# A change to a kernel

A Trainium2 kernel in raw Bass. Each change is traced through the code before it is run; then its result is given, and at the end why.

## The inputs

From the reference program:

~~~python
D_MODEL = 1024
BATCH = 1
SEQ = 256
DEPTH = 1
CTX_LEN = 256
GRID_W = 64
D_FOURIER = D_MODEL // 2
FOURIER_GROUPS = 4
FOURIER_GROUP_DIM = D_FOURIER // FOURIER_GROUPS
D_REC = D_MODEL - D_FOURIER
REC_HEADS = 4
REC_HEAD_DIM = D_REC // REC_HEADS
CHUNK = 64
SUB_CHUNK = 16
N_EXPERTS = 16
EC_CAPACITY_FACTOR = 2
D_EXPERT = 2816
NORM_EPS = 1e-6
D_IN = D_FOURIER + 5 * D_REC
N_ADA = 6
HEAD_DIM = 64
N_ATTN_HEADS = (D_MODEL // 2) // HEAD_DIM
ATTN_WIDTH = N_ATTN_HEADS * HEAD_DIM
MOBA_BLOCK = 256
MOBA_TOPK = 3
Q_CHUNK = 128
SGU_WIDTH = D_MODEL // 2
N_SGU_GROUPS = 8
SGU_GROUP_DIM = SGU_WIDTH // N_SGU_GROUPS
SGU_CHUNK = 128
D_FF = 4 * D_MODEL
N_MOD = 6
IN_WIDTH = 3 * ATTN_WIDTH + 2 * SGU_WIDTH + 2 * D_MODEL
EPS = 1e-6
_first_inputs = second_inputs
_narrow_inputs = second_inputs
DEPTH_3 = 2
N_ATT_HEADS = 8
ATT_WIDTH = N_ATT_HEADS * HEAD_DIM
N_CONV_GROUPS = 8
CONV_WIDTH = 512
MIX_WIDTH = ATT_WIDTH + CONV_WIDTH
IN_COLS = 4 * ATT_WIDTH + 4 * CONV_WIDTH
def setup_inputs(seed=0):
    out = dict(first_inputs(seed))
    for name, value in second_inputs(seed + 1).items():
        if name != "x":
            out[name + "_2"] = value
    for name, value in third_inputs(seed + 2).items():
        if name != "x":
            out[name + "_3"] = value
    return out
def setup_inputs(seed=0):
    import zlib
    import numpy as np
    out = dict(_drawn_inputs(seed))
    spreads = {}
    factors = {'ctx': 2.885,
     'c_ctx': 3.389,
     'g_mix': 4.074,
     'lb_logits': 3.625,
     'g_rec': 7.449,
     'g_ffn': 3.747,
     'b_ada_3': 8.0,
     'pre_norm_g_3': 7.95,
     'rel_bias_3': 8.0,
     'post_norm_g_3': 8.0}
    for name, (base, spread) in spreads.items():
        noise = np.random.default_rng([zlib.crc32(name.encode()), seed]).standard_normal(out[name].shape)
        drawn = base * np.exp(spread * noise) if base else spread * noise
        out[name] = jnp.asarray(drawn.astype(out[name].dtype))
    for name, factor in factors.items():
        out[name] = (out[name] * factor).astype(out[name].dtype)
    return out
~~~

## The kernel

This version passes the check below. Parts that the changes do not touch are left out, as marked.

~~~python
from contextlib import ExitStack
import numpy as np
import concourse.bass as bass
from concourse import mybir
F32 = mybir.dt.float32
F32R = mybir.dt.float32r
I32 = mybir.dt.int32
ALU = mybir.AluOpType
ACT = mybir.ActivationFunctionType
AX_X = mybir.AxisListType.X
P = 128
T = 256
NT = T // P
D = 1024
KD = D // P
EPS = 1e-6
HEADS = 4
EXPERTS = 16
SLOTS = 2 * T // EXPERTS
F_EXP = 2816
CG = 4
FJ = F_EXP // CG
FC = F_EXP // P
ATT = 8
FF = 4096
LAYERS3 = 2
NEG = -1e30
WCOL = 384
UNIT = KD * WCOL
RING = 4
HI = 4
ADA_PASS = 3072
ADA_J = ADA_PASS // CG
EXP_UNITS = 24
LEVELS = 8
VECTORS = [("c", 8), ("c_ctx", 8), ("c_2", 8), ("c_3", 8), ("b_ada", 48), ("g_mix", 8), ("lb_logits", 16),
           ("g_rec", 4), ("g_ffn", 8), ("g_final", 8), ("b_ada_2", 48), ("g_mix_2", 8), ("g_ffn_2", 8),
           ("g_final_2", 8), ("b_ada_3", 48), ("pre_norm_g_3", 16), ("post_norm_g_3", 16), ("conv_w_3", 24)]
VCOL = {}
# ... lines 40 to 43 left out
NVEC = _at
CONSTS = [("ident", 128), ("ones", 128), ("dft_feat", 256), ("dft_cos", 512), ("dft_sin", 512),
          ("causal", 512), ("tri", 128), ("slots", 32), ("levels", LEVELS * 128)]
CCOL = {}
# ... lines 48 to 51 left out
NCONST = _at
def constants():
    out = np.zeros((P, NCONST), np.float32)
    def put(name, a):
        at, k = CCOL[name]
        out[:, at:at + k] = np.asarray(a).reshape(P, k)
# ... lines 58 to 82 left out
    count = sum(((n <= w // 2) & (n % d == 0)).astype(int) for w, d in ((128, 1), (512, 4), (2048, 16)))
# ... lines 84 to 87 left out
BROW_EVERY = 3
QKV = 4 + 4 + 2
class Plan:
    def __init__(self):
        self.n = 0
        self.ready = {}
        self.fill = [0] * RING
        self.blocks = 0
        self.inner = 0
        self.splits = []
    def unit(self, dmas=1):
        u = self.n
        self.n += 1
        self.fill[u % RING] += 16 * dmas
        self.ready[u] = self.fill[u % RING]
        return u
    def block(self, u, last, **kw):
        b = self.blocks
        self.blocks += 1
        return dict(u=u, b=b, last=last, done=self.step(u, last), **kw)
    def step(self, u, last):
        if last:
            return "unit_used", u + 1
        self.inner += 1
        return "block_done", self.inner
    def split(self, u, col, w, done=None):
        self.splits.append(dict(u=u, col=col, w=w, done=done))
        return len(self.splits) - 1
# ... lines 116 to 136 left out
def shares(units):
    n = sum(len(g["items"]) for g in units) - QKV
    return [((n + ATT - 1 - h) // ATT - 1, 1) for h in range(ATT)]
def out_by(units, n):
    return 1 + max(it["b"] for g in units for it in g["items"] if it["n"] <= n < it["n"] + (2 if it["turned"] else 1))
def build(nc, inp, scratch, out):
# ... lines 143 to 145 left out
    def ada_after(i):
        if i < KD:
            ada[1].append(plan.unit())
# ... lines 149 to 189 left out
    with ctx:
        sems = {}
        def S(name):
            if name not in sems:
                sems[name] = ctx.enter_context(nc.semaphore(name))
            return sems[name]
        w_ready = [S(f"w_ready{i}") for i in range(RING)]
        def sb(name, shape, dt=F32):
            return ctx.enter_context(nc.sbuf_tensor(name, shape, dt))[:]
        with nc.sbuf_tensor("ring", [P, RING, UNIT], F32) as ring_t:
            ring = ring_t[:]
        ring_lo = sb("ring_lo", [P, RING, UNIT], F32R)
        w_hi = sb("w_hi", [P, HI, KD, P], F32R)
        X = sb("X", [P, KD, T])
        vec = sb("vec", [P, NVEC])
        const = sb("const", [P, NCONST])
        conds = sb("conds", [P, KD, 32])
        rows = sb("rows", [P, 2, ADA_J // 2])
        mod = sb("mod", [P, 6, 24])
        modc = sb("modc", [P, 24])
        scl = sb("scl", [P, 8, 8])
        rs = sb("rs", [P, HEADS * T])
        small = sb("small", [P, 64])
        WR = sb("WR", [P, KD, EXPERTS])
        def arena_parts(name, at, n):
            with nc.sbuf_tensor(name + "_before", [P, at], F32):
                with nc.sbuf_tensor(name, [P, n], F32R) as part:
                    return part[:]
        x_parts = arena_parts("x_parts", 2 * 1024, 4 * 1024)
        ctx_parts = arena_parts("ctx_parts", 6 * 1024, 4 * 1024)
        ff_parts = arena_parts("ff_parts", 8 * 1024, 16 * 1024)
        arena = sb("arena", [P, 26 * 1024])
        ps = ctx.enter_context(nc.psum_tensor("ps", [P, 8, 512], F32))
        def ar(at, *shape):
            n = 1
            for s in shape:
                n *= s
            a = arena[:, at:at + n]
            if len(shape) == 2:
                a = a.rearrange("p (a b) -> p a b", a=shape[0])
            if len(shape) == 3:
                a = a.rearrange("p (a b c) -> p a b c", a=shape[0], b=shape[1])
            return a
        def C(name):
            at, k = CCOL[name]
            return const[:, at:at + k]
        ident, ones = C("ident"), C("ones")
        def V(name, n=0, k=1):
            return vec[:, VCOL[name] + n:VCOL[name] + n + k]
        K1 = 1024
        SQ = ar(0, KD, T)
        XN = ar(2 * K1, KD, T)
        H = ar(4 * K1, KD, T)
        CTX = ar(6 * K1, KD, T)
        HC = ar(8 * K1, KD, T)
        FG = ar(10 * K1, 8, T)
        KG = ar(12 * K1, 8, T)
        FGC = ar(14 * K1, 8, T)
        KGC = ar(16 * K1, 8, T)
        U = ar(18 * K1, HEADS, T)
        Q = ar(19 * K1, HEADS, T)
        VT = ar(20 * K1, NT, 512)
        VC = ar(21 * K1, NT, 512)
        SG = ar(22 * K1, HEADS, T)
        TA = ar(23 * K1, 1024)
        TB = ar(24 * K1, 512)
        TAC = ar(8 * K1, 1024)
        TBC = ar(9 * K1, 512)
        DFT = ar(2 * K1, NT, HEADS, T)
        QG = ar(0, 8, T)
        AT = ar(6 * K1, NT, HEADS, T)
        KT = ar(8 * K1, NT, 8, P)
        S0 = ar(14 * K1, 8, P)
        ROOTS = ar(0, NT * HEADS, P)
        CAT = ar(4 * K1, KD, T)
        Z = ar(18 * K1, HEADS, T)
        WF = ar(24 * K1 + 512, HEADS, P)
        HTOK = ar(6 * K1, NT, D)
        XS = ar(8 * K1, KD, EXPERTS * SLOTS)
        PG = ar(16 * K1, NT, EXPERTS, CG * SLOTS)
        SEL = ar(1 * K1, NT, EXPERTS, SLOTS)
        PGT = ar(12 * K1, EXPERTS, T)
        SIL = ar(16 * K1, 2, FJ // 2)
        HID = ar(17 * K1, FJ)
        HIDT = ar(18 * K1, FC, SLOTS)
        YE = ar(19 * K1, 256)
        XCUR = ar(19 * K1 + 256, KD, SLOTS)
        PGCUR = ar(19 * K1 + 512, T)
        MOE = ar(2 * K1, KD, T)
        AFFT = ar(21 * K1, T)
        WORK = ar(21 * K1 + 256, T)
        MASK = ar(21 * K1 + 512, T)
        POS = ar(21 * K1 + 768, T)
        AFF = ar(22 * K1, NT, EXPERTS)
        POST = ar(22 * K1 + 32, NT, EXPERTS)
        ONE = ar(22 * K1 + 256, T)
        RELB = ar(23 * K1, ATT, P)
        OFFS = ar(24 * K1, 512)
        REL = ar(22 * K1, ATT)
        BROW = ar(25 * K1, 2, 512)
        QA = ar(6 * K1, 4, T)
        KA = ar(7 * K1, 4, T)
        VA = ar(8 * K1, NT, 512)
        UA = ar(9 * K1, 4, T)
        VS = ar(10 * K1, NT, 512)
        GA = ar(11 * K1, KD, T)
        GB = ar(13 * K1, KD, T)
        SC = ar(15 * K1, 2, 512)
        PT = ar(16 * K1, 2, 512)
        AO = ar(17 * K1, 4, T)
        SGO = ar(18 * K1, 4, T)
        VSN = ar(19 * K1, NT, 512)
        WS = ar(20 * K1, ATT, P)
        GS = ar(21 * K1, 512)
        BS = ar(21 * K1 + 512, 4, P)
        MG = H
        HFF = ar(8 * K1, FF // P, T)
        HQ = ar(9 * K1, 4, T)
        CU = ar(10 * K1, 4, T)
        CB = ar(11 * K1, 4, T)
        CC = ar(12 * K1, 4, T)
        CS = ar(13 * K1, 4, T)
        ZP = ar(22 * K1, 4, T + 2)
        BIAS = ar(18 * K1, ATT, NT * T)
        MIX3 = ar(15 * K1, KD, T)
        CAT3 = ar(24 * K1, KD, T)
        X_HI = x_parts[:, 0:2 * K1].rearrange("p (k t) -> p k t", k=KD)
        X_LO = x_parts[:, 2 * K1:4 * K1].rearrange("p (k t) -> p k t", k=KD)
        C_HI = ctx_parts[:, 0:2 * K1].rearrange("p (k t) -> p k t", k=KD)
        C_LO = ctx_parts[:, 2 * K1:4 * K1].rearrange("p (k t) -> p k t", k=KD)
        FF_LO = ff_parts[:, 0:8 * K1].rearrange("p (k t) -> p k t", k=FF // P)
        FF_HI = ff_parts[:, 8 * K1:16 * K1].rearrange("p (k t) -> p k t", k=FF // P)
        def slot(u, *shape, of=ring):
            n = 1
            for s in shape:
                n *= s
            a = of[:, u % RING, 0:n]
            if len(shape) == 2:
                return a.rearrange("p (a b) -> p a b", a=shape[0])
            if len(shape) == 3:
                return a.rearrange("p (a b c) -> p a b c", a=shape[0], b=shape[1])
            return a
        def gate_selection(eng, t):
            full = [P, EXPERTS, CG, SLOTS]
            eng.tensor_tensor(PG[:, t, :, :].rearrange("p e (j s) -> p e j s", j=CG),
                              SEL[:, t, :, :].unsqueeze(2).broadcast_to(full),
                              AFF[:, t, :].unsqueeze(2).unsqueeze(3).broadcast_to(full),
                              ALU.mult).then_inc(S(f"gated{t}"), 1)
        block = ctx.enter_context(nc.Block())
        @block.sync
        def _(sp):
            def load(u, dst, src):
                if u >= RING:
                    sp.wait_ge(S("unit_used"), u - RING + 1)
                sp.dma_start(dst, src).then_inc(w_ready[u % RING], 16)
            def load_ada(p, which=range(KD)):
                w, h = [(inp["w_ada"][0], 0), (inp["w_ada"][0], 1), (inp["w_ada_2"][0], 0),
                        (inp["w_ada_2"][0], 1), (inp["w_ada_3"][0], 0), (inp["w_ada_3"][1], 0)][p]
                for kc in which:
                    u = ada[p][kc]
                    load(u, slot(u, ADA_PASS), w[kc * P:(kc + 1) * P, h * ADA_PASS:(h + 1) * ADA_PASS])
            def load_dense(units, w, after=lambda i: None):
                view = w.rearrange("(k p) n -> p k n", p=P)
                for i, g in enumerate(units):
                    load(g["u"], slot(g["u"], KD, g["w"]), view[:, :, g["c0"]:g["c0"] + g["w"]])
                    after(i)
# ... lines 356 to 362 left out
            def after_in1(i):
                if i < KD:
                    load_ada(1, [i])
                if i == 2:
                    sp.dma_start(const[:, 2 * P:], inp["const"][:, 2 * P:]).then_inc(S("const_in"), 16)
                    sp.dma_start(WF, inp["w_fourier"][0].rearrange("g c d -> c g d")).then_inc(S("late_in"), 16)
                    sp.dma_start(WR[:], inp["w_router"][0].rearrange("(k p) e -> p k e", p=P)).then_inc(S("late_in"), 16)
# ... lines 370 to 398 left out
            load_dense(out2, inp["w_out_2"][0])
            load_dense(ff1, inp["w_ff1_2"][0])
            v = inp["w_ff2_2"][0].rearrange("(b k p) n -> b p k n", b=FF // D, p=P)
            for g in ff2:
                for b, u in enumerate(g["us"]):
                    load(u, slot(u, KD, g["w"]), v[b, :, :, g["c0"]:g["c0"] + g["w"]])
            for l in range(LAYERS3):
                load_dense(in3[l], inp["w_in_3"][l])
                load_dense(out3[l], inp["w_out_3"][l])
            sp.wait_ge(S("x_final"), KD)
            sp.dma_start(out, X[:]).then_inc(S("stored"), 16)
            sp.wait_ge(S("stored"), 16)
        @block.tensor
        def _(pe):
            def unit_ready(u):
                pe.wait_ge(w_ready[u % RING], plan.ready[u])
            def count(ins, name):
                ins.then_inc(S(name), 1)
            def ada_unit(p, kc):
                u = ada[p][kc]
                unit_ready(u)
                if kc == 0 and p > 0:
                    pe.wait_ge(S("rows_out"), p)
                for i in range(2):
                    for j in range(CG):
                        at = ADA_J * j + ADA_J // 2 * i
                        m = pe.matmul(ps[32 * j:32 * j + 32, 6 + i, 0:ADA_J // 2], conds[:, kc, :],
                                      ring[:, u % RING, at:at + ADA_J // 2], start=(kc == 0),
                                      stop=(kc == KD - 1), skip_group_check=True)
                count(m, "unit_used")
            def turn(p):
                pe.wait_ge(S("rows_out"), p + 1)
                if p > 0:
                    pe.wait_ge(S("mod_ready"), p)
                pick = ident.rearrange("p (j c) -> p j c", j=CG)[:, :, 0:4]
                for q in range(6):
                    m = pe.matmul(ps[:, 4, 16 * q:16 * q + 16], rows[:, q // 3, P * (q % 3):P * (q % 3) + P], pick,
                                  start=True, stop=True, skip_group_check=True)
                count(m, "turned")
            def parts(hi, lo, x_hi, x_lo):
                return (hi, x_hi), (lo, x_hi), (hi, x_lo)
            def dense_blocks(units, src, first, after=lambda i: None):
                for gi, g in enumerate(units):
                    lo = slot(g["u"], KD, g["w"], of=ring_lo)
                    for it in g["items"]:
                        pe.wait_ge(S("w_split"), it["s"] + (2 if it["turned"] else 1))
                        if it["b"] >= 4:
                            pe.wait_ge(S("evacuated"), it["b"] - 3)
                        bank = it["b"] % 4
                        h = src(it)
                        i = it["s"] % HI
# ... lines 450 to 458 left out
                                else:
                                    x = [a[:, k, :] for a in h]
                                    wl = lo[:, k, it["col"]:it["col"] + P]
                                    for j, (w, a) in enumerate(parts(w_hi[:, i, k, :], wl, *x)):
                                        m = pe.matmul(ps[:, bank, 0:T], w, a, start=(k == 0 and j == 0),
                                                      stop=(k == KD - 1 and j == 2))
                            first = None
                        count(m, "unit_used" if it["last"] else "block_done")
                        if it["last"]:
                            after(gi)
                        yield
            def dense(units):
                for _ in dense_blocks(units, lambda it: (X_HI, X_LO), split_input()):
                    pass
            inputs_split = [0]
            def split_input():
                inputs_split[0] += KD
                return inputs_split[0] - KD
            norms = [0]
            def sum_squares(sq=SQ):
                norms[0] += 1
                for c in range(KD):
                    pe.wait_ge(S("squared"), KD * (norms[0] - 1) + c + 1)
                    m = pe.matmul(ps[:, 5, 0:T], ones, sq[:, c, :], start=(c == 0), stop=(c == KD - 1))
                count(m, "summed")
            pe.wait_ge(S("small_in"), 16)
            sum_squares()
            pe.wait_ge(S("conds_ready"), 1)
            for kc in range(2):
                ada_unit(0, kc)
            sum_squares()
            for kc in range(2, KD):
                ada_unit(0, kc)
            turn(0)
            lat = split_input()
            split_input()
            def in1_src(it):
                if it["src"] == "lat":
                    return X_HI, X_LO
                pe.wait_ge(S("x_split"), 2 * KD)
                return C_HI, C_LO
            rest = dense_blocks(in1, in1_src, lat, lambda i: ada_unit(1, i) if i < KD else None)
            pe.wait_ge(S("mod_ready"), 1)
            for h in range(ATT):
# ... lines 503 to 505 left out
                if h >= 2:
                    pe.wait_ge(S("brow_out"), h - 1)
                m = pe.matmul(ps[:, 4 + h % 2, 0:511], RELB[0:33, h, :], OFFS[0:33, 0:511], start=True, stop=True)
                count(m, "brow")
            for _ in rest:
# ... lines 511 to 515 left out
            def fill(k):
                for _ in range(k):
                    if todo:
                        p, kc = todo.pop(0)
                        ada_unit(p, kc)
                        if kc == KD - 1:
                            turn(p)
            pe.wait_ge(S("const_in"), 16)
            for t in range(NT):
                for g in range(HEADS):
                    m = pe.matmul(ps[:, 2 * t + g // 2, T * (g % 2):T * (g % 2) + T], U[:, g, P * t:P * t + P],
                                  C("dft_feat"), start=True, stop=True)
            count(m, "dft_feat")
            fill(2)
# ... lines 530 to 538 left out
            for g in range(HEADS):
                m = pe.matmul(ps[:, g, 0:T], WF[:, g, :], Z[:, g, :], start=True, stop=True)
            count(m, "fourier")
            fill(1)
# ... lines 543 to 550 left out
            for n in range(LEVELS):
# ... lines 552 to 555 left out
                if n < LEVELS - 1:
                    mm = 1 << n
                    for t in range(NT):
                        for h in range(HEADS):
                            for d in range(2):
# ... lines 561 to 563 left out
                                m = pe.matmul(o[:, :, half, :], KG[:, 4 * d + h, P * t:P * t + P],
                                              r[:, :, half, :], start=True, stop=True, skip_group_check=True)
                else:
                    for h in range(HEADS):
                        for d in range(2):
                            m = pe.matmul(ps[:, base + d, P * h:P * h + P], KG[:, 4 * d + h, P * d:P * d + P],
                                          QG[:, 4 * d + h, P * (1 - d):P * (1 - d) + P], start=True, stop=True,
                                          skip_group_check=True)
                count(m, "level")
                if 2 <= n < 6:
# ... lines 574 to 577 left out
                    for g in range(4):
                        m = pe.transpose(ps[:, 5, P * g:P * g + P],
                                         KGC[:, 4 * (i % 2) + g, P * (i // 2):P * (i // 2) + P], ident)
                    count(m, "kt")
                if n >= 6:
# ... lines 583 to 696 left out
            def attention(rest, units):
                for _ in range(QKV):
                    next(rest)
                def scores(h):
                    n = heads_done[0] + h
                    if h == 0:
                        pe.wait_ge(S("evacuated"), out_by(units, 11))
                    if n >= 2:
                        pe.wait_ge(S("scores_read"), n - 1)
                    r = 64 * (h % 2)
                    for t in range(NT):
                        m = pe.matmul(ps[:, 4 + n % 2, T * t:T * t + T], QA[r:r + 64, h // 2, P * t:P * t + P],
                                      KA[r:r + 64, h // 2, :], start=True, stop=True)
                    count(m, "scores")
                def turn_probs(h):
                    n = heads_done[0] + h
                    pe.wait_ge(S("probs"), n + 1)
                    if n >= 1:
                        pe.wait_ge(S("pt_out"), n)
                    for kt in range(NT):
                        for t in range(NT):
                            m = pe.transpose(ps[:, 6, T * kt + P * t:T * kt + P * t + P],
                                             SC[:, n % 2, T * t + P * kt:T * t + P * kt + P], ident)
                    count(m, "pt")
                def values(h):
                    n = heads_done[0] + h
                    pe.wait_ge(S("pt_out"), n + 1)
                    if n >= 2 and h % 2 == 0:
                        pe.wait_ge(S("ao_out"), n // 2)
                    r = 64 * (h % 2)
                    for kt in range(NT):
                        m = pe.matmul(ps[r:r + 64, 7, 0:T], VA[:, kt, 64 * h:64 * h + 64],
                                      PT[:, n % 2, T * kt:T * kt + T], start=(kt == 0), stop=(kt == 1))
                    count(m, "ao")
# ... lines 731 to 745 left out
            for t in range(NT):
                for g in range(ATT):
                    r = 64 * (g % 2)
                    m = pe.matmul(ps[r:r + 64, g // 2, P * t:P * t + P], VSN[:, t, 64 * g:64 * g + 64], WS[:, g, :],
                                  start=True, stop=True, skip_group_check=True)
            count(m, "sgu")
            pe.wait_ge(S("ao_out"), heads_done[0] // 2)
# ... lines 753 to 765 left out
            for g in ff2:
                for b, u in enumerate(g["us"]):
                    lo = slot(u, KD, g["w"], of=ring_lo)
                    pe.wait_ge(S("ff_split"), KD * (b + 1))
                    for it, (_, s) in zip(g["items"], g["at"][b]):
# ... lines 771 to 773 left out
                        for k in range(KD):
                            wl = lo[:, k, it["col"]:it["col"] + P]
                            x = FF_HI[:, KD * b + k, :], FF_LO[:, KD * b + k, :]
                            for j, (w, a) in enumerate(parts(w_hi[:, s % HI, k, :], wl, *x)):
                                m = pe.matmul(ps[:, it["b"] % 4, 0:T], w, a, start=(b == 0 and k == 0 and j == 0),
                                              stop=(b == FF // D - 1 and k == KD - 1 and j == 2), skip_group_check=True)
                        count(m, plan.splits[s]["done"][0])
            sum_squares()
# ... lines 782 to 788 left out
        def _(act):
            made = {}
            def link(ins, name):
                made[name] = made.get(name, 0) + 1
                ins.then_inc(S(name), 1)
                act.wait_ge(S(name), made[name])
            def mark(ins, name):
                made[name] = made.get(name, 0) + 1
                ins.then_inc(S(name), 1)
            def rows_out(p):
                act.wait_ge(S("unit_used"), ada[p][-1] + 1)
                if p > 0:
                    act.wait_ge(S("turned"), p)
                mark(act.activation(rows[:, :, :], ps[:, 6:8, 0:ADA_J // 2], ACT.Copy), "rows_out")
            split_next = [0]
            def high_parts(end, group_end="end"):
                while split_next[0] < min(end, starts[group_end]):
                    s = split_next[0]
                    c = plan.splits[s]
                    act.wait_ge(w_ready[c["u"] % RING], plan.ready[c["u"]])
                    if s >= HI:
                        act.wait_ge(S(plan.splits[s - HI]["done"][0]), plan.splits[s - HI]["done"][1])
                    mark(act.activation(w_hi[:, s % HI, :, :], slot(c["u"], KD, c["w"])[:, :, c["col"]:c["col"] + P],
                                        ACT.Copy), "w_high")
                    split_next[0] += 1
            group = ["out1"]
            def evacuate(it, dst, func=ACT.Copy, scale=1.0):
                if "s" in it:
                    high_parts(it["s"] + HI, group[0])
                act.wait_ge(S(it["done"][0]), it["done"][1])
                src = ps[:, it["b"] % 4, 0:T]
                if it.get("turned"):
                    src = ps[:, it["b"] % 4, :].rearrange("p (t n) -> p t n", t=NT)
                mark(act.activation(dst, src, func, scale=scale), "evacuated")
            norm_no = [0]
            root_no = [0]
            def root():
                root_no[0] += 1
                act.preload_act_table(ACT.Sqrt)
                act.wait_ge(S("mean_square"), root_no[0])
                mark(act.activation(rs[:, 0:T], rs[:, 0:T], ACT.Sqrt), "rooted")
            def modulate(dst, shift, src=XN, rooted=False, high=None):
                norm_no[0] += 1
                k = norm_no[0]
                if not rooted:
                    root()
                act.wait_ge(S("scale_ready"), k)
                a = k % 8
                for c in range(KD):
                    act.wait_ge(S("normed"), KD * (k - 1) + c + 1)
                    if shift is None:
                        mark(act.activation(dst[:, c, :], src[:, c, :], ACT.Copy, scale=scl[:, a, c:c + 1]), "scaled")
                    else:
                        mark(act.activation(dst[:, c, :], src[:, c, :], ACT.Identity, scale=scl[:, a, c:c + 1],
                                            bias=shift[:, c:c + 1]), "modulated")
                        if high is not None:
                            mark(act.activation(high[:, c, :], src[:, c, :], ACT.Identity, scale=scl[:, a, c:c + 1],
                                                bias=shift[:, c:c + 1]), "x_high")
            act.wait_ge(S("vec_in"), 16)
# ... lines 848 to 850 left out
            act.wait_ge(S("lb_sub"), 1)
            mark(act.activation(small[:, 16:32], small[:, 0:16], ACT.Exp), "lb_exp")
            root()
            root()
            rows_out(0)
            def bias_row(h):
                act.wait_ge(S("brow"), h + 1)
                if h >= 2:
                    act.wait_ge(S(f"bias_stored{h % 2}"), 16 * (h // 2))
                link(act.activation(BROW[:, h % 2, 0:511], ps[:, 4 + h % 2, 0:511], ACT.Copy), "brow_out")
                act.dma_start(scratch[h:h + 1, 0:P * 512].rearrange("a (q j) -> q (a j)", q=P)[:, 0:511],
                              BROW[:, h % 2, 0:511]).then_inc(S(f"bias_stored{h % 2}"), 16)
            high_parts(starts["in1"] + 3)
            modulate(H, mod[:, 0, 0:8], rooted=True, high=X_HI)
            modulate(HC, modc[:, 0:8], src=CTX, rooted=True, high=C_HI)
            done = 0
            for g in in1:
# ... lines 868 to 883 left out
            act.wait_ge(S("dft_feat"), 1)
            mark(act.activation(ar(2 * K1, 4, 512), ps[:, 0:4, :], ACT.Copy), "dft_out")
            act.wait_ge(S("dft_tok"), 1)
            mark(act.activation(Z, ps[:, 0:4, 0:T], ACT.Copy), "z_out")
            act.wait_ge(S("fourier"), 1)
            mark(act.activation(CAT[:, 0:HEADS, :], ps[:, 0:4, 0:T], ACT.Copy), "fourier_out")
            for i in range(4):
                act.wait_ge(S("kt"), i + 1)
                k = 4 * (i % 2)
                mark(act.activation(KT[:, i // 2, k:k + 4, :], ps[:, 5, :].rearrange("p (g d) -> p g d", g=4),
                                    ACT.Copy), "kt_out")
                if i == 0:
                    rows_out(2)
            for i in range(2):
                act.wait_ge(S("s0"), i + 1)
                mark(act.activation(S0[:, 4 * i:4 * i + 4, :], ps[:, 5, :].rearrange("p (g d) -> p g d", g=4),
                                    ACT.Copy), "s0_out")
                if i == 0:
                    rows_out(3)
            group[0] = "in2"
            high_parts(starts["out1"] + 3)
            act.preload_act_table(ACT.Sqrt)
            act.wait_ge(S("o_mean"), 1)
            mark(act.activation(rs[:, 0:NT * HEADS], rs[:, 0:NT * HEADS], ACT.Sqrt), "o_rooted")
            for g in out1:
                for it in g["items"]:
# ... lines 910 to 912 left out
            for t in range(NT):
                for i in range(2):
                    mark(act.activation(HTOK[:, t, 512 * i:512 * i + 512], ps[:, 2 * t + i, :], ACT.Copy), "h_tok")
            act.wait_ge(S("logit_max"), 1)
            for t in range(NT):
                mark(act.activation(AFF[:, t, :], AFF[:, t, :], ACT.Exp, bias=small[:, 40 + t:41 + t],
                                    accum_out=small[:, 42 + t:43 + t]), "aff_exp")
            rows_out(4)
            for c in range(KD):
                act.wait_ge(S("xs"), c + 1)
                mark(act.activation(XS[:, c, :], ps[:, c % 4, :], ACT.Copy), "xs_out")
            for g in range(EXPERTS // 2):
                act.wait_ge(S("pgt"), g + 1)
                mark(act.activation(PGT[:, 2 * g:2 * g + 2, :], ps[:, g % 4, :].rearrange("p (e t) -> p e t", e=2),
                                    ACT.Copy), "pgt_out")
            rows_out(5)
# ... lines 929 to 962 left out
            def gating_norm(h):
                if h == 3:
                    act.wait_ge(S("evacuated"), out_by(in2, 19))
                    for t in range(NT):
                        link(act.activation(SQ[:, 2 * t:2 * t + 2, :], VS[:, t, :].rearrange("p (a b) -> p a b", a=2),
                                            ACT.Square, accum_out=small[:, 44 + t:45 + t]), "vs_sq")
                if h == 5:
                    act.wait_ge(S("vs_mean"), 1)
                    mark(act.activation(small[:, 44:46], small[:, 44:46], ACT.Sqrt), "vs_rooted")
            heads = [0]
            def softmax_exp(rest, units, between=lambda h: None):
                def exp(n):
                    act.wait_ge(S("row_max"), n + 1)
                    for t in range(NT):
                        mark(act.activation(SC[:, n % 2, T * t:T * t + T], SC[:, n % 2, T * t:T * t + T], ACT.Exp,
                                            bias=small[:, 48 + 2 * (n % 2) + t:49 + 2 * (n % 2) + t],
                                            accum_out=small[:, 52 + 2 * (n % 2) + t:53 + 2 * (n % 2) + t]), "p_exp")
# ... lines 980 to 983 left out
                for n in range(n0, n0 + ATT):
# ... lines 985 to 989 left out
                    if n >= 2:
                        act.wait_ge(S("ao"), n - 1)
                    mark(act.activation(PT[:, n % 2, :], ps[:, 6, :], ACT.Copy), "pt_out")
                    for _ in range(shares(units)[n - n0][1]):
                        next(rest)
# ... lines 995 to 1043 left out
        def _(dve):
            made = {}
            def link(ins, name="dve_step"):
                made[name] = made.get(name, 0) + 1
                ins.then_inc(S(name), 1)
                dve.wait_ge(S(name), made[name])
            def waits(name, n):
                dve.wait_ge(S(name), n)
            tt, ts, stt = dve.tensor_tensor, dve.tensor_scalar, dve.scalar_tensor_tensor
            norms = [0]
            before = []
            modulations = {"modulated": 0, "scaled": 0}
            squares = [0]
            def square(c, src):
                link(tt(SQ[:, c, :], src[:, c, :], src[:, c, :], ALU.mult), "squared")
            def normalise(src, dst=XN, then=lambda c: None):
                norms[0] += 1
                k = norms[0]
                if before:
                    waits(*before.pop())
                waits("summed", k)
                r = rs[:, 0:T]
                link(ts(r, ps[:, 5, 0:T], 1.0 / D, EPS, ALU.mult, ALU.add), "mean_square")
                waits("rooted", k)
                link(dve.reciprocal(r, r))
                for c in range(KD + 2):
                    if c < KD:
                        link(tt(dst[:, c, :], src[:, c, :], r, ALU.mult), "normed")
                    if c >= 2:
                        then(c - 2)
            split_no = [0]
            def low(x, hi, lo, c, k=1):
                for i in range(c, c + k):
                    link(tt(lo[:, i, :], x[:, i, :], hi[:, i, :].bitcast(F32), ALU.subtract), "x_split")
            def low_modulated(c, x=H, hi=X_HI, lo=X_LO):
                split_no[0] += 1
                waits("x_high", split_no[0])
                low(x, hi, lo, c)
            def split(x, c, k=1):
                link(dve.tensor_copy(X_HI[:, c:c + k, :], x[:, c:c + k, :]))
                low(x, X_HI, X_LO, c, k)
            scales = [0]
            def scale_columns(gain, plus_one=None, times=None):
                scales[0] += 1
                a = scl[:, scales[0] % 8, :]
                if times is not None:
                    link(tt(a, gain, times, ALU.mult), "scale_ready")
                elif plus_one is None:
                    link(dve.tensor_copy(a, gain), "scale_ready")
                else:
                    link(stt(a, plus_one, 1.0, gain, ALU.add, ALU.mult), "scale_ready")
            def rms(src, gain, plus_one=None, times=None, by="modulated", then=lambda c: None):
                scale_columns(gain, plus_one, times)
                modulations[by] += KD
                normalise(src, then=then)
                before.append((by, modulations[by]))
            def final_square(c):
                waits("scaled", modulations["scaled"] - KD + c + 1)
                square(c, X)
            def mod_in(p):
                waits("turned", p + 1)
                bias = [V("b_ada", 0, 24), V("b_ada", 24, 24), V("b_ada_2", 0, 24), V("b_ada_2", 24, 24),
                        V("b_ada_3", 0, 24), V("b_ada_3", 24, 24)][p]
                v = ps[:, 4, 0:96].rearrange("p (q j c) -> p j q c", q=6, j=CG)
                bias = bias.rearrange("p (j q) -> p j q", j=CG)
                if p == 0:
                    link(tt(modc[:, :].rearrange("p (j q) -> p j q", j=CG), v[:, :, :, 1], bias, ALU.add))
                link(tt(mod[:, p, :].rearrange("p (j q) -> p j q", j=CG), v[:, :, :, (0, 0, 2, 2, 3, 3)[p]], bias,
                        ALU.add), "mod_ready")
            def residual(units):
                for g in units:
                    for it in g["items"]:
                        waits("evacuated", it["b"] + 1)
                        link(tt(X[:, it["n"], :], X[:, it["n"], :], SQ[:, it["n"], :], ALU.add))
                        square(it["n"], X)
            link(dve.memset(conds[:], 0.0), "conds_zero")
# ... lines 1120 to 1128 left out
            waits("rel_in", 32)
            link(dve.tensor_copy(RELB[0:33, :, :], REL[0:33, :].unsqueeze(2).broadcast_to([33, ATT, P])), "relb")
            waits("lb_exp", 1)
            link(tt(small[:, 32:40], small[:, 16:24], small[:, 24:32], ALU.add))
            link(dve.reciprocal(small[:, 40:48], small[:, 32:40]))
            link(tt(small[:, 0:8], small[:, 16:24], small[:, 40:48], ALU.mult))
            link(ts(small[:, 8:16], small[:, 0:8], -1.0, 1.0, ALU.mult, ALU.add), "lb_ready")
            normalise(X)
            for c in range(KD):
# ... lines 1138 to 1148 left out
            for g in range(8):
                link(ts(FG[:, g, :], FG[:, g, :], small[:, 8 + g:9 + g], small[:, g:g + 1], ALU.mult, ALU.add))
            link(ts(KG, FG, -1.0, 1.0, ALU.mult, ALU.add))
            for d in range(2):
                link(tt(QG[:, 4 * d:4 * d + 4, :], Q, FG[:, 4 * d:4 * d + 4, :], ALU.mult),
# ... lines 1154 to 1156 left out
            def level_out(n, level):
                waits("level", n + 1)
                base = 2 * (n % 2)
                if level < LEVELS:
                    mask = C("levels")[:, P * level:P * level + P].bitcast(I32)
                    for t in range(NT):
                        link(dve.copy_predicated(AT[:, t, :, P * t:P * t + P],
                                                 mask.unsqueeze(1).broadcast_to([P, HEADS, P]),
                                                 ps[:, base + t, :].rearrange("p (h x) -> p h x", h=HEADS)),
                             "dve_step" if t == 0 else "level_out")
# ... lines 1167 to 1173 left out
            for n in range(LEVELS):
# ... lines 1175 to 1177 left out
                def halves(a, d):
                    return a[:, 4 * d:4 * d + 4, :].rearrange("p g (b two m) -> p (g b) two m", two=2, m=m)
                nb = T // m
                pair = cur[:, 0:8 * nb].rearrange("p (x two) -> p x two", two=2)
                for a, side in ((KG, 0), (QG, 1)) if n < LEVELS - 1 else ((QG, 1),):
                    for d in range(2):
                        s = side ^ d
                        v = halves(a, d)[:, :, s, :]
                        tot = pair[:, 2 * nb * d:2 * nb * d + 2 * nb, 1 - s]
                        link(tt(v, v, tot.unsqueeze(2).broadcast_to([P, 2 * nb, m]), ALU.mult),
                             "qk_ready" if a is QG and d == 1 else "dve_step")
                if n < LEVELS - 1:
# ... lines 1190 to 1198 left out
            O = ar(K1, HEADS, T)
# ... lines 1200 to 1250 left out
            with dve.Fori(0, EXPERTS) as e:
# ... lines 1252 to 1256 left out
                waits("scattered", e + 2)
                tt(moe, moe, ps[:, 4:8, :], ALU.add).then_inc(S("acc_done"), 1)
                waits("acc_done", e + 2)
            for c in range(KD):
# ... lines 1261 to 1266 left out
            def gating_values(h):
                if h == 4:
                    waits("vs_sq", 2)
                    link(ts(small[:, 44:46], small[:, 44:46], 1.0 / 512, EPS, ALU.mult, ALU.add), "vs_mean")
                if h == 6:
                    waits("vs_rooted", 1)
                    link(dve.reciprocal(small[:, 44:46], small[:, 44:46]))
                    for t in range(NT):
                        link(stt(VSN[:, t, :], VS[:, t, :], small[:, 44 + t:45 + t], GS, ALU.mult, ALU.mult),
                             "dve_step" if t == 0 else "vsn")
            heads = [0]
            def softmax(bias, ao_out, between=lambda h: None):
                def max_of(h):
                    n = heads[0] + h
                    waits("scores", n + 1)
                    if n >= 2:
                        waits("pt", n - 1)
                    s, b = SC[:, n % 2, :], 2 * (n % 2)
                    link(tt(s, ps[:, 4 + n % 2, :], bias(h), ALU.add), "scores_read")
                    link(dve.tensor_reduce(small[:, 56 + b:58 + b], s.rearrange("p (t k) -> p t k", t=NT), AX_X, ALU.max))
                    link(ts(small[:, 48 + b:50 + b], small[:, 56 + b:58 + b], -1.0, None, ALU.mult), "row_max")
                def divide(h):
                    n = heads[0] + h
                    b = 2 * (n % 2)
                    waits("p_exp", NT * (n + 1))
                    link(dve.reciprocal(small[:, 56 + b:58 + b], small[:, 52 + b:54 + b]))
                    for t in range(NT):
                        s = SC[:, n % 2, T * t:T * t + T]
                        link(ts(s, s, small[:, 56 + b + t:57 + b + t], None, ALU.mult), "dve_step" if t == 0 else "probs")
                def pair_out(c):
                    waits("ao", heads[0] + 2 * c + 2)
                    link(ao_out(c), "ao_out")
# ... lines 1299 to 1363 left out
                def add_mixer(c):
                    waits("scaled", (2 + l) * KD + c + 1)
                    link(tt(X[:, c, :], X[:, c, :], SQ[:, c, :], ALU.add), "x_final" if l == LAYERS3 - 1 else "dve_step")
                    if l < LAYERS3 - 1:
                        square(c, X)
# ... lines 1369 to 1372 left out
            def link(ins, name="pool_step"):
                made[name] = made.get(name, 0) + 1
                ins.then_inc(S(name), 1)
                pool.wait_ge(S(name), made[name])
            split_next = [0]
            def low_parts(end):
                while split_next[0] < end:
                    s = split_next[0]
                    c = plan.splits[s]
                    at = slice(c["col"], c["col"] + P)
                    pool.wait_ge(S("w_high"), s + 1)
                    pool.tensor_tensor(slot(c["u"], KD, c["w"], of=ring_lo)[:, :, at], slot(c["u"], KD, c["w"])[:, :, at],
                                       w_hi[:, s % HI, :, :].bitcast(F32), ALU.subtract).then_inc(S("w_split"), 1)
                    split_next[0] += 1
# ... lines 1387 to 1423 left out
def kernel(**inputs):
# ... lines 1425 to 1427 left out
    def feature_major(x):
        return np.ascontiguousarray(x.reshape(T, KD, P).transpose(2, 1, 0))
# ... lines 1430 to 1446 left out
    inp = {n: nc.dram_tensor("in_" + n, v.shape, mybir.dt.from_np(v.dtype), kind="ExternalInput").ap()
           for n, v in arrays.items()}
    scratch = nc.dram_tensor("bias_rows", (ATT, 129 * 512), F32).ap()
    out = nc.dram_tensor("out_xT", (P, KD, T), F32, kind="ExternalOutput").ap()
# ... lines 1451 to 1454 left out
~~~

## The check

Each version is built for the chip and then run in the instruction-level simulator with its race detector on. The run must end, and the outputs must be finite and agree with the reference within bounds. A version can fail by a data race, a semaphore race, a deadlock, NaN or inf, wrong values, a read of memory that it has not written, or a refusal by the build. The simulator fills memory that was never written with NaN and refuses most reads of bytes that still belong to an earlier tile. The race detector takes semaphore waits and drains, with what follows from them, as order. Queue order serves between TensorE's matmuls and transposes, except in the row-tile case below; on another engine it does not order a compute instruction's write after an earlier compute instruction's read, whatever the distance. It also counts as data races, when nothing orders them, two engines on one PSUM bank and 32-partition quadrant, reads included; two matmuls from different row tiles of one tiling mode into one bank and quadrant; and two Pool instructions in which different Q7 cores both read or both write the same 16 partitions, the cores being counted from each operand's start partition. A wait on an engine's compute instruction covers its earlier compute instructions. Most reads of SBUF or PSUM bytes last written under another tensor's name are refused, padding included.

## Change 1, to the kernel above

~~~diff
--- before.py
+++ after.py
@@ -208,7 +208,8 @@
         mod = sb("mod", [P, 6, 24])
         modc = sb("modc", [P, 24])
         scl = sb("scl", [P, 8, 8])
-        rs = sb("rs", [P, HEADS * T])
+        rs = sb("rs", [P, 32])
+        DIAGONAL = sb("inverses", [P, NT * P])
         small = sb("small", [P, 64])
         WR = sb("WR", [P, KD, EXPERTS])
         def arena_parts(name, at, n):
@@ -414,6 +415,7 @@
                 pe.wait_ge(w_ready[u % RING], plan.ready[u])
             def count(ins, name):
                 ins.then_inc(S(name), 1)
+            norms = [0]
             def ada_unit(p, kc):
                 u = ada[p][kc]
                 unit_ready(u)
@@ -428,6 +430,7 @@
                 count(m, "unit_used")
             def turn(p):
                 pe.wait_ge(S("rows_out"), p + 1)
+                pe.wait_ge(S("mean_square"), norms[0])
                 if p > 0:
                     pe.wait_ge(S("mod_ready"), p)
                 pick = ident.rearrange("p (j c) -> p j c", j=CG)[:, :, 0:4]
@@ -474,13 +477,16 @@
             def split_input():
                 inputs_split[0] += KD
                 return inputs_split[0] - KD
-            norms = [0]
             def sum_squares(sq=SQ):
                 norms[0] += 1
                 for c in range(KD):
                     pe.wait_ge(S("squared"), KD * (norms[0] - 1) + c + 1)
-                    m = pe.matmul(ps[:, 5, 0:T], ones, sq[:, c, :], start=(c == 0), stop=(c == KD - 1))
+                    for t in range(NT):
+                        m = pe.matmul(ps[:, 4 + t, 0:1], sq[:, c, P * t:P * t + P], ones[:, 0:1], start=(c == 0),
+                                      stop=(c == KD - 1))
                 count(m, "summed")
+                pe.wait_ge(S("diagonal"), norms[0])
+                count(pe.matmul(ps[:, 5, T:2 * T], ones, DIAGONAL, start=True, stop=True), "spread")
             pe.wait_ge(S("small_in"), 16)
             sum_squares()
             pe.wait_ge(S("conds_ready"), 1)
@@ -826,7 +832,7 @@
                 root_no[0] += 1
                 act.preload_act_table(ACT.Sqrt)
                 act.wait_ge(S("mean_square"), root_no[0])
-                mark(act.activation(rs[:, 0:T], rs[:, 0:T], ACT.Sqrt), "rooted")
+                mark(act.activation(rs[:, 0:NT], rs[:, 0:NT], ACT.Sqrt), "rooted")
             def modulate(dst, shift, src=XN, rooted=False, high=None):
                 norm_no[0] += 1
                 k = norm_no[0]
@@ -1062,10 +1068,15 @@
                 if before:
                     waits(*before.pop())
                 waits("summed", k)
-                r = rs[:, 0:T]
-                link(ts(r, ps[:, 5, 0:T], 1.0 / D, EPS, ALU.mult, ALU.add), "mean_square")
+                root = rs[:, 0:NT]
+                link(ts(root, ps[:, 4:4 + NT, 0], 1.0 / D, EPS, ALU.mult, ALU.add), "mean_square")
                 waits("rooted", k)
-                link(dve.reciprocal(r, r))
+                link(dve.reciprocal(root, root))
+                full = [P, NT, P]
+                link(tt(DIAGONAL.rearrange("p (t x) -> p t x", t=NT), ident.unsqueeze(1).broadcast_to(full),
+                        root.unsqueeze(2).broadcast_to(full), ALU.mult), "diagonal")
+                waits("spread", k)
+                r = ps[:, 5, T:2 * T]
                 for c in range(KD + 2):
                     if c < KD:
                         link(tt(dst[:, c, :], src[:, c, :], r, ALU.mult), "normed")
~~~

### Trace

1. Hunks in order.
   - `rs` shrinks from `[P, 1024]` to `[P, 32]`, and a new SBUF tensor `DIAGONAL` is `[P, 256]`.
   - `norms = [0]` moves up in the tensor block.
   - `turn` gains a wait on `mean_square`.
   - `sum_squares` now writes column 0 of banks 4 and 5, then waits for a new semaphore `diagonal`, writes columns 256..511 of bank 5 and counts `spread`.
   - The ScalarE root works on `rs[:, 0:2]`.
   - `normalise` reads `ps[:, 4:6, 0]`, builds `DIAGONAL`, and takes `r` as `ps[:, 5, 256:512]`.

2. Space and bounds. The old tensor took 4096 bytes per partition; the two new ones take 128 + 1024 = 1152, so use falls. Printed uses of `rs` reach at most `0:NT * HEADS`, 8 columns. Some lines of the o-norm are left out, and no printed line exceeds 32.

3. Is the arithmetic the same? For t=0, `lhsT = sq[:, c, 0:128]` (K=128 features, M=128 tokens) and `rhs = ones[:, 0:1]` give a [128, 1] column: the sum over features for token p. Eight values of c accumulate, with start at c=0 and stop at c=7. The t=0 and t=1 groups interleave but live in banks 4 and 5, so neither `start` clears the other's bits. `root` is [128, 2]. `DIAGONAL[p, t, x] = ident[p, x] * root[p, t]`, and `ones.T @ DIAGONAL` yields `root[x, t]` at column 128t + x on every partition. That is the old broadcast `r`, so the values agree.

4. Operand legality and first writes. The normed `tt` has one SBUF input and one PSUM input, within the limit of one PSUM tensor input that the Trainium skill states on its PSUM page. `ts` writes SBUF from PSUM, and the matmul outputs are fp32. `DIAGONAL` is written in full before `diagonal` counts, and PE waits for that count. `ident` is read by VectorE after `waits("summed", k)`; PE summed only after `pe.wait_ge(S("small_in"), 16)`. The load lines are left out, but the later load begins at column 256, so `ident` and `ones` belong to the early one.

5. Does `DIAGONAL` suffer a write before the previous spread has read it? In norm k VectorE does `waits("spread", k)` before the loop, so norm k+1 writes it afterwards. `mean_square`, `diagonal` and `spread` each have one incrementing engine and monotone targets (1, 2, 3, ...), so no wait can be met by a different increment.

6. Can the new wait deadlock PE? At norm 1: PE counts `summed` 1; VectorE forms `mean_square` 1; ScalarE, at its first `root()`, counts `rooted` 1; VectorE counts `diagonal` 1; PE goes on. At norm 2 the question is whether VectorE could sit in `mod_in(0)`, waiting for `turned` 1. ScalarE runs `root()`, `root()`, `rows_out(0)`, so `rows_out` 1, which `turn(0)` needs, already came after `mean_square` 2; hence `mod_in(0)` must follow the start of the second `normalise`. No cycle appears. The added wait in `turn` asks for `norms[0]`, already reached because PE passed `diagonal` of the same norm.

7. Bank 4. After a norm, `turn` and `brow` write it. VectorE's only norm read of bank 4 is `mean_square`, which precedes `diagonal`, for which PE waits. In the other direction, bank 4 reads by VectorE (`mod_in`, `scores_read`, the `moe` add) that precede the squares in its queue carry links or a wait of their own, so the next `sum_squares`, which waits on `squared`, is ordered behind them. Where the later `mod_in` calls stand is left out.

8. Bank 5 after norm 1. `r` used to be SBUF, so bank 5 was free once `mean_square` had read it. Now all eight normed `tt` instructions read bank 5. PE's second `sum_squares` writes column 0 of bank 5 after `squared` 9. The printed order has `normalise(X)` with no `then`, followed by `for c in range(KD):`. Squares for the second norm cannot come before `mean_square` 1, since PE would already have raced on bank 5 in the passing version, so they come after the whole call and each normed link is behind them. That pair is ordered.

9. Bank 5 after norm 2 and in attention. `brow` at h=1 writes bank 5 after `mod_ready` 1; with `mod_in(0)` after the second `normalise` the reads are finished. The scores at bank 5 wait for `evacuated` of dense items that consumed all eight split chunks, each behind its normed chunk. These close as far as the printed lines go.

10. Bank 5 between two adjacent norms. The loop is `for c in range(KD + 2)`: normed c, and from c=2 on `then(c - 2)`. Two callbacks taking a chunk index issue squares: `final_square` does `waits("scaled", modulations["scaled"] - KD + c + 1)` and `square(c, X)`, and `add_mixer` ends with `square(c, X)` when l=0. `rms` raises `modulations[by]` by 8 before `normalise(src, then=then)`, which is what the `- KD + c + 1` needs inside the loop. The calls themselves are in left-out lines, but the hook, its lag of two chunks and these bodies fit each other.
   - Trip c=2: normed 2, then `final_square(0)` links `squared` to KD*(n-1)+1 for the next norm n.
   - PE has passed `spread` n-1 and stands in the next `sum_squares`, at `pe.wait_ge(S("squared"), KD * (norms[0] - 1) + 1)`. It is met, so PE writes `ps[:, 4, 0:1]` and `ps[:, 5, 0:1]`.
   - Trip c=3 on VectorE: `tt(dst[:, 3, :], src[:, 3, :], r, ALU.mult)` reads `ps[:, 5, 256:512]`.
   - Trips c=4..7 read it again while PE issues c=1..5 as the squares arrive.

11. Does any line order those? PE waits only for `squared`, whose first count precedes normed 3. VectorE waits for `scaled` from ScalarE and for its own links, never for the new matmuls until `summed` n, after the loop. The columns are disjoint (0 against 256..511), but the Trainium skill's PSUM page says a TensorE write and a VectorE read of the same bank and quadrant collide even at disjoint columns. All four quadrants are involved. In the old code the same overlap in time was harmless, since `r` was in SBUF.

12. Weighing. Values, space, deadlock and semaphores close. The remaining fault is the PSUM bank 5 conflict between the t=1 matmul of the next `sum_squares` and the still-running normed reads, present at each norm whose callback squares for the following one. Nothing orders it on any schedule, and the race detector counts it. The reservation is that the call sites passing `then=final_square` and `then=add_mixer` are left out. The forecast is a data race.

Verdict before the run: it fails with a data race (chance of passing: 13 in 100).

### Result

The version failed with a data race.

~~~text
PsumBankConflict: PSUM bank conflict (core 0): PE WRITE(ps) and the earlier DVE READ(ps) both use PSUM bank 5, partitions 0-31, and nothing orders them: the earlier instruction is DVE instruction #287 and engine PE is only synchronized with DVE instructions through #286.
Prior Instruction I-10667 : DVE TensorTensor wait:S[squared]>=33 out=[dt.float32@arena_set+2816:[[26624, 128], [1, 256]]] in=[dt.float32@X_set+768:[[2048, 128], [1, 256]], dt.float32@ps_set+2816:[[4096, 128], [1, 256]]] op=AluOpType.mult  update:S[normed]++1
Current Instruction I-2925 :  PE Matmult out=[dt.float32@ps_set+2560:[[4096, 128], [1, 1]]] in=[dt.float32@const_set+128:[[3232, 128], [1, 1]], dt.float32@arena_set+128:[[26624, 128], [1, 128]]] start_tensor_calc=True stop_tensor_calc=False tile_size=(128, 128) tile_position=(0, 0) 
~~~

## Trying a fix

Steps 10 and 11 found it: the read is normed chunk 3 (`X_set+768`), issued after `squared` 33; the write, `ps_set+2560`, is bank 5 column 0 in the next sum. `r = ps[:, 5, T:2 * T]` set it off. All bank 5 reads must end before the first callback square; one SBUF copy achieves that.

~~~diff
--- before.py
+++ after.py
@@ -211,4 +211,5 @@
         rs = sb("rs", [P, 32])
         DIAGONAL = sb("inverses", [P, NT * P])
+        INVERSE = sb("inverse_rows", [P, T])
         small = sb("small", [P, 64])
         WR = sb("WR", [P, KD, EXPERTS])
@@ -1077,5 +1078,6 @@
                         root.unsqueeze(2).broadcast_to(full), ALU.mult), "diagonal")
                 waits("spread", k)
-                r = ps[:, 5, T:2 * T]
+                r = INVERSE
+                link(dve.tensor_copy(r, ps[:, 5, T:2 * T]))
                 for c in range(KD + 2):
                     if c < KD:
~~~

The linked copy completes before any normed chunk or callback square, so the next sum's wait on `squared` covers the last bank 5 read. Earlier normed links protect `INVERSE` from being overwritten early. The three tensors take 2176 bytes per partition against the old 4096, and the copy leaves the values unchanged. The remaining risk is a hidden bank 4 conflict with a later `mod_in`, whose call is left out; it seems unlikely because `turn` waits on `mod_ready`. Chance of passing: 85 in 100.

The patched version passed the check.

The pass confirms that ending the bank 5 reads with a linked copy cures the fault; the patched version was not run on a chip. It gives up reading the inverse from PSUM and 1024 of the 2944 bytes saved. "All bank 5 reads must end before the first callback square" is too strong: making the next sum wait would also serve. The forecast guessed about `mod_in`; `turn(p)` waiting on `mod_ready` p orders PE, later sums included, behind the earlier `mod_in` calls, but not the next sum behind `mod_in(p)`.

## Why change 1 failed

The deciding rule is the Trainium skill's, on its PSUM page: two engines on one bank and quadrant at the same time conflict even at disjoint columns. The earlier kernel kept `r` in SBUF, so a norm's last read of bank 5 was at `mean_square`, before any callback. A chip could be harmed too, if the two accesses meet in time: the page measured wrong read data and error 1004 for such pairs. This kernel was not run on one.

The trace in hindsight. Steps 10 and 11 decided it.

One slip in step 10: "while PE issues c=1..5" during the reads. Square 5 is issued only after normed 7, the last read, so of these only c=1..4 can overlap the reads of trips 4..7.

Step 8 placed the second norm's squares by an inference from the passing version; those lines are left out. Step 10 inferred the `then=` calls, and the result settles that squares do run inside a normed loop. No second fault was named, and the patched version's pass is consistent with the closings on values and deadlock.

To carry over. When an operand moves from SBUF into a PSUM bank, take its last read and check that the next access by another engine to that bank, in any of the same 32-partition quadrants, is ordered after it, whatever columns each uses. A wait on a callback's count inside the loop covers only the reads before that callback.
